# A change to a kernel

A Trainium2 kernel in Tile for eight cores. Each change is traced through the code before it is run; then its result is given, and at the end why.

## The inputs

From the reference program:

~~~python
D_MODEL = 1024
BATCH = 1
SEQ = 256
DEPTH = 2
CHUNK = 64
Q_BLOCK = 128
HEAD_DIM = 64
FOX_HEADS = 8
SB_HEADS = 8
FOX_WIDTH = FOX_HEADS * HEAD_DIM
SB_WIDTH = SB_HEADS * HEAD_DIM
BRANCH_WIDTH = FOX_WIDTH
N_BRANCHES = 2
IN_WIDTH = 3 * FOX_WIDTH + FOX_HEADS + 3 * SB_WIDTH + N_BRANCHES * D_MODEL
PEER_HEADS = 8
PEER_DK = 128
N_KEYS = 128
N_EXPERTS = N_KEYS * N_KEYS
PEER_TOPK = 16
PEER_BLOCK = 128
EPS = 1e-6
kernel_name = "hybrid_fox_stickbreak_peer_adaln"
_drawn_inputs = setup_float32
def setup_float32(seed: int = 0) -> dict:
    key = jax.random.key(0)
    ks = jax.random.split(key, 18)
    D = D_MODEL
    def nrm(k, shape, s):
        return jax.random.normal(k, shape, jnp.float32) * s
    return {
        "x": nrm(ks[0], (BATCH, SEQ, D), 1.0),
        "c": nrm(ks[1], (BATCH, D), 1.0),
        "ada_w": nrm(ks[2], (DEPTH, D, 6 * D), 0.5 * D ** -0.5),
        "ada_b": nrm(ks[3], (DEPTH, 6 * D), 0.02),
        "attn_norm": 1.0 + nrm(ks[4], (DEPTH, D), 0.02),
        "ffn_norm": 1.0 + nrm(ks[5], (DEPTH, D), 0.02),
        "w_in": nrm(ks[6], (DEPTH, D, IN_WIDTH), D ** -0.5),
        "fox_bf": jnp.linspace(1.0, 5.0, FOX_HEADS, dtype=jnp.float32)[None, :]
                  + nrm(ks[7], (DEPTH, FOX_HEADS), 0.1),
        "fox_q_gain": 1.0 + nrm(ks[8], (DEPTH, HEAD_DIM), 0.02),
        "fox_k_gain": 1.0 + nrm(ks[9], (DEPTH, HEAD_DIM), 0.02),
        "w_branch": nrm(ks[10], (DEPTH, N_BRANCHES, BRANCH_WIDTH, D), BRANCH_WIDTH ** -0.5),
        "w_out": nrm(ks[11], (DEPTH, D, D), D ** -0.5),
        "peer_wq": nrm(ks[12], (DEPTH, D, PEER_HEADS * PEER_DK), D ** -0.5),
        "peer_k1": nrm(ks[13], (DEPTH, PEER_HEADS, N_KEYS, PEER_DK // 2), (PEER_DK // 2) ** -0.5),
        "peer_k2": nrm(ks[14], (DEPTH, PEER_HEADS, N_KEYS, PEER_DK // 2), (PEER_DK // 2) ** -0.5),
        "peer_u": nrm(ks[15], (DEPTH, N_EXPERTS, D), D ** -0.5),
        "peer_v": nrm(ks[16], (DEPTH, N_EXPERTS, D), 1.0),
    }
def setup_float32(seed=0):
    import zlib
    import numpy as np
    out = dict(_drawn_inputs(seed))
    spreads = {}
    factors = {'attn_norm': 3.087, 'fox_q_gain': 5.63, 'fox_k_gain': 5.832}
    for name, (base, spread) in spreads.items():
        noise = np.random.default_rng([zlib.crc32(name.encode()), seed]).standard_normal(out[name].shape)
        drawn = base * np.exp(spread * noise) if base else spread * noise
        out[name] = __import__('jax').numpy.asarray(drawn.astype(out[name].dtype))
    for name, factor in factors.items():
        out[name] = (out[name] * factor).astype(out[name].dtype)
    return out
def setup_inputs():
    return {k: jnp.asarray(v).astype(jnp.bfloat16) for k, v in setup_float32(0).items()}
~~~

## The kernel

This version passes the check below. Lines that stand in the diff are not repeated here, as marked.

~~~python
import numpy as np
import concourse.bass as bass
import concourse.tile as tile
from concourse import mybir
ACT = mybir.ActivationFunctionType
ALU = mybir.AluOpType
AX = mybir.AxisListType
F32 = mybir.dt.float32
BF16 = mybir.dt.bfloat16
F16 = mybir.dt.float16
U32 = mybir.dt.uint32
I32 = mybir.dt.int32
# ... lines 13 to 21 stand in the diff
        "peer_v": (None, eight, None),
    }
def _constants():
    p = np.arange(128)
    ident = np.eye(128)
    foxmask = np.concatenate([np.zeros((128, 128)), np.where(p[None, :] > p[:, None], NEG, 0.0)], 1)
    tri = (p[:, None] <= p[None, :]).astype(np.float64)
    lneg = -(p[:, None] >= p[None, :]).astype(np.float64)
    strict = (p[:, None] < p[None, :]).astype(np.float64)
# ... lines 31 to 42 stand in the diff
        o += c.shape[1]
    return np.concatenate(cols, 1).astype(np.float32), offs
def kernel(tc, ins, outs):
    nc = tc.nc
    out = outs[0]
    pid = nc.partition_id()
    V, S, G, T = nc.vector, nc.scalar, nc.gpsimd, nc.tensor
    from contextlib import ExitStack
    with ExitStack() as es:
        cp = es.enter_context(tc.sbuf_pool(name="const", bufs=1))
        wp = es.enter_context(tc.sbuf_pool(name="w", bufs=1))
        st = es.enter_context(tc.sbuf_pool(name="st", bufs=2))
        wk = es.enter_context(tc.sbuf_pool(name="wk", bufs=1))
        sm = es.enter_context(tc.sbuf_pool(name="sm", bufs=2))
        ps = es.enter_context(tc.psum_pool(name="ps", bufs=1))
        def pst(shape, dt, tag, bufs):
            return ps.tile(shape, dt, name=tag, tag=tag, bufs=bufs)
        xown = wk.tile([128, 2, 128], BF16, name="xown", tag="xown")
        nc.sync.dma_start(out=xown[:], in_=ins["x"][0, :, bass.ds(pid * 128, 128)].rearrange("(a p) d -> p a d", p=128))
        cnp, offs = _constants()
        ctab = nc.inline_tensor(cnp)
        cf = cp.tile([128, cnp.shape[1]], F32, name="cf")
        nc.scalar.dma_start(out=cf[:], in_=ctab[:, :])
        def csl(i):
# ... lines 67 to 80 stand in the diff
        V.memset(negones_f[:], -1.0)
        invd = cp.tile([128, 8], F32, name="invd")
        V.memset(invd[:], 1.0 / 1024)
        inv64 = cp.tile([64, 64], F32, name="inv64")
# ... lines 85 to 111 stand in the diff
                nc.sync.dma_start(out=win[:, :, dst0:dst0 + n], in_=src[:, :, bass.ds(pid * n + off, n)])
            for g in range(2):
# ... lines 114 to 132 stand in the diff
        def load_u(l):
            uT = wp.tile([128, 8, 2048], BF16, name="uT", tag="uT")
            for c8 in range(8):
                un = st.tile([128, 2, 1024], BF16, name="un", tag="un", bufs=3)
                nc.sync.dma_start(out=un[:], in_=ins["peer_u"][l, c8 * 256:(c8 + 1) * 256, :].rearrange("(i p) d -> p i d", p=128))
                for dk in range(0, 8, 4):
                    pt = pst([128, 4, 256], BF16, "tr", 2)
                    for d4 in range(4):
                        for i in range(2):
                            T.transpose(pt[:, d4, i * 128:(i + 1) * 128],
                                        un[:, i, (dk + d4) * 128:(dk + d4 + 1) * 128], ident)
                    dst = uT[:, dk:dk + 4, c8 * 256:(c8 + 1) * 256]
                    if dk == 0:
                        V.tensor_copy(dst, pt[:])
                    else:
                        S.copy(dst, pt[:])
            return uT
        def load_v(l):
            v = wp.tile([128, 16, 1024], BF16, name="vw", tag="vw")
            for q in range(2):
                nc.sync.dma_start(out=v[:, q * 8:(q + 1) * 8, :],
                                  in_=ins["peer_v"][l, q * 1024:(q + 1) * 1024, :].rearrange("(i p) d -> p i d", p=128))
            return v
        def allgather(dst, src):
            with tc.collective(replica_groups=GROUPS, shared_outs=[dst], sems=1) as cc:
                inc = cc.remote_dma_broadcast_einops(dst, src, remote_sem=cc.sems[0], repeat="R p f -> S p R f")
                cc.wait_inc(cc.sems[0], 16, acquire=[dst])
        def alltoall(dst, src):
# ... lines 161 to 196 stand in the diff
        xres = wk.tile([128, 256], F32, name="xres", tag="xres", bufs=2)
        V.tensor_copy(xres[:], pt[:].rearrange("p a t -> p (a t)"))
        def split(l, name, tag, src):
            if l == 0:
                t = wk.tile([128, 2, 256], BF16, name=name, tag=tag)
                S.copy(t[:, 0, :], src)
                V.tensor_tensor(t[:, 1, :], src, t[:, 0, :], op=ALU.subtract)
            else:
                t = wk.tile([128, 1, 256], F16, name=name, tag=tag)
                V.tensor_copy(t[:, 0, :], src)
            return t
        def gather(l, name, src):
            P = 2 if l == 0 else 1
            t = wk.tile([128, 8, P, 256], BF16 if l == 0 else F16, name=name, tag="gat", bufs=2)
            allgather(t[:].rearrange("p r a f -> p r (a f)"), src[:].rearrange("p a f -> p (a f)"))
            return t
        def norm_mod(l, w2, xres):
            sq = wk.tile([128, 256], F32, name="sq", tag="r")
            V.tensor_tensor(sq[:], xres[:], xres[:], op=ALU.mult)
            pm = pst([128, 512], F32, "mm", 4)
            T.matmul(pm[0:1, 0:256], lhsT=invd[:, 0:1], rhs=sq[:], start=True, stop=True)
            part = wk.tile([1, 256], F32, name="part", tag="part")
            V.tensor_copy(part[:], pm[0:1, 0:256])
            parts = wk.tile([8, 256], F32, name="parts", tag="parts")
            with tc.collective(replica_groups=GROUPS, shared_outs=[parts[:]], sems=1) as cc:
                cc.remote_dma_broadcast_einops(parts[:], part[:], remote_sem=cc.sems[0], repeat="R p f -> S (R p) f")
                cc.wait_inc(cc.sems[0], 16, acquire=[parts[:]])
# ... lines 224 to 239 stand in the diff
            KP = [(k, a) for k in range(8) for a in range(P)]
            pqk = pst([128, 2, 256], F32, "mm", 4)
            for j in range(2):
                for k, a in KP:
                    T.matmul(pqk[:, j, :], lhsT=win[:, k, j * 128:(j + 1) * 128], rhs=h[:, k, a, :],
                             start=(k + a == 0), stop=(k == 7 and a == P - 1))
            pv = pst([128, 2, 256], F32, "mm", 4)
            for a in range(2):
                for k, b in KP:
                    T.matmul(pv[:, a, 0:129], lhsT=h[:, k, b, a * 128:(a + 1) * 128], rhs=win[:, k, 256:385],
                             start=(k + b == 0), stop=(k == 7 and b == P - 1))
            qk = wk.tile([128, 2, 256], F32, name="qk", tag="qk")
            S.mul(qk[64:128, 0, :], pqk[64:128, 0, :], 0.125)
            V.tensor_copy(qk[64:128, 1, :], pqk[64:128, 1, :])
            sq2 = wk.tile([64, 2, 256], F32, name="sq2", tag="sq2")
            S.square(sq2[:], pqk[0:64, :, :])
            pn = pst([128, 512], F32, "mm", 4)
            T.matmul(pn[0:64, :], lhsT=inv64[:], rhs=sq2[:].rearrange("p a t -> p (a t)"), start=True, stop=True)
            rq = wk.tile([64, 2, 256], F32, name="rq", tag="sq2")
            S.activation(rq[:].rearrange("p a t -> p (a t)"), pn[0:64, :], ACT.Ln, bias=epsc[0:64, 0:1])
            S.activation(rq[:], rq[:], ACT.Exp, scale=-0.5)
            gq = sm.tile([64, 2], F32, name="gq", tag="gq")
            V.tensor_scalar_mul(gq[:, 0:1], cols[0:64, 52 + l:53 + l], 0.125)
            V.tensor_copy(gq[:, 1:2], cols[0:64, 54 + l:55 + l])
            for j in range(2):
                V.scalar_tensor_tensor(qk[0:64, j, :], in0=pqk[0:64, j, :], scalar=gq[:, j:j + 1], in1=rq[:, j, :],
                                       op0=ALU.mult, op1=ALU.mult)
            vb = wk.tile([128, 2, 128], AD, name="vb", tag="vb")
            S.copy(vb[:], pv[:, :, 0:128])
            fu = sm.tile([128, 2], F32, name="fu", tag="fu")
            V.tensor_scalar(fu[:], pv[:, :, 128], bft[:, l:l + 1], -1.0, op0=ALU.add, op1=ALU.mult)
            fe = sm.tile([128, 2], F32, name="fe", tag="fe")
            V.tensor_scalar_min(fe[:], fu[:], 40.0)
            S.activation(fe[:], fe[:], ACT.Exp)
            S.activation(fe[:], fe[:], ACT.Ln, bias=1.0)
            nf = sm.tile([128, 2], F32, name="nf", tag="nf")
            V.tensor_tensor(nf[:], fu[:], fe[:], op=ALU.max)
# ... lines 277 to 283 stand in the diff
            V.tensor_scalar_min(az[:], pz[:, 0:384], 40.0)
            S.activation(az[:], az[:], ACT.Exp)
            S.activation(az[:], az[:], ACT.Ln, bias=1.0)
            sp = wk.tile([128, 384], F32, name="sp", tag="sp")
            V.tensor_tensor(sp[:], pz[:, 0:384], az[:], op=ALU.max)
            V.tensor_tensor(sp[:], sp[:], c_m01, op=ALU.mult)
            T.matmul(pz[:, 0:256], lhsT=c_lneg, rhs=sp[:, 0:256], start=False, stop=True, skip_group_check=True)
            T.matmul(pz[:, 128:256], lhsT=negones_f[:], rhs=sp[:, 256:384], start=False, stop=True, skip_group_check=True)
            T.matmul(pz[:, 256:384], lhsT=c_lneg, rhs=sp[:, 256:384], start=False, stop=True, skip_group_check=True)
# ... lines 293 to 299 stand in the diff
            T.matmul(pS0[:, 0:128], lhsT=ident, rhs=foxmask[:, 128:256], start=False, stop=True)
            T.matmul(pS[:, 128:384], lhsT=qk[0:64, 0, 128:256], rhs=qk[0:64, 1, :], start=True, stop=False)
            T.matmul(pS[:, 128:256], lhsT=nfb[:, 0, :], rhs=c_tri, start=False, stop=False, skip_group_check=True)
            T.matmul(pS[:, 256:384], lhsT=nfb[:, 0, :], rhs=ones_f[:], start=False, stop=False, skip_group_check=True)
            T.matmul(pS[:, 256:384], lhsT=nfb[:, 1, :], rhs=c_tri, start=False, stop=False, skip_group_check=True)
            T.matmul(pS[:, 128:384], lhsT=ident, rhs=foxmask, start=False, stop=True)
            pf = wk.tile([128, 384], AD, name="pf", tag="pf")
            nm = sm.tile([128, 2], F32, name="nm", tag="nm")
            ss = sm.tile([128, 2], F32, name="ss", tag="ss")
            for a, (lo, hi) in enumerate([(0, 128), (128, 384)]):
                pSa = pS if a else pS0
                V.tensor_reduce(nm[:, a:a + 1], pSa[:, lo:hi], axis=AX.X, op=ALU.max, negate=True)
                S.activation(pf[:, lo:hi], pSa[:, lo:hi], ACT.Exp, bias=nm[:, a:a + 1], accum_out=ss[:, a:a + 1])
            V.reciprocal(ss[:], ss[:])
            for a, (lo, hi) in enumerate([(0, 128), (128, 384)]):
                V.tensor_scalar_mul(pf[:, lo:hi], pf[:, lo:hi], ss[:, a:a + 1])
            ptf = pst([128, 3, 128], AD, "tr", 2)
            idt = csl(0) if l == 0 else ident16[:]
            T.transpose(ptf[:, 0, :], pf[:, 0:128], idt)
            T.transpose(ptf[:, 1, :], pf[:, 128:256], idt)
            T.transpose(ptf[:, 2, :], pf[:, 256:384], idt)
            pTf = wk.tile([128, 384], AD, name="pTf", tag="pTf")
            V.tensor_copy(pTf[:], ptf[:].rearrange("p a t -> p (a t)"))
            pyt = pst([128, 512], F32, "mm", 4)
            pyt2 = pst([128, 512], F32, "mm", 4)
            yT = wk.tile([128, 256], F32, name="yT", tag="yT")
            for g, (pp, pt) in enumerate([(pTf, pyt), (pTs, pyt2)]):
                sl = slice(64 * g, 64 * g + 64)
                T.matmul(pt[sl, 0:256], lhsT=vb[:, 0, sl], rhs=pp[:, 0:256], start=True, stop=True)
                T.matmul(pt[sl, 128:256], lhsT=vb[:, 1, sl], rhs=pp[:, 256:384], start=False, stop=True, skip_group_check=True)
                if g == 0:
                    V.tensor_copy(yT[sl, :], pt[sl, 0:256])
                else:
                    S.copy(yT[sl, :], pt[sl, 0:256])
            pg = pst([128, 2, 256], F32, "mm", 4)
            for g in range(2):
                for k, a in KP:
# ... lines 337 to 346 stand in the diff
            pbs = [pb0, pb1]
            for g in range(2):
                sl = slice(64 * g, 64 * g + 64)
                for hh, a in KP:
                    T.matmul(pbs[g][:, 0:256], lhsT=wb[sl, hh, :], rhs=yall[sl, hh, a, :],
                             start=(hh + a == 0), stop=(hh == 7 and a == P - 1))
            mg = gate
            V.tensor_tensor(mg[:, 0, :], pbs[0][:, 0:256], gate[:, 0, :], op=ALU.mult)
            V.tensor_tensor(mg[:, 1, :], pbs[1][:, 0:256], gate[:, 1, :], op=ALU.mult)
            V.tensor_tensor(mg[:, 0, :], mg[:, 0, :], mg[:, 1, :], op=ALU.add)
            mall = gather(l, "mall", split(l, "mp", "hp", mg[:, 0, :]))
            po = pst([128, 512], F32, "mm", 4)
            for k, a in KP:
                T.matmul(po[:, 0:256], lhsT=wo[:, k, :], rhs=mall[:, k, a, :], start=(k + a == 0), stop=(k == 7 and a == P - 1))
            xres2 = wk.tile([128, 256], F32, name="xres", tag="xres", bufs=2)
# ... lines 362 to 503 stand in the diff
        for a in range(2):
            T.transpose(pt[:, a, :], xb[:, a * 128:(a + 1) * 128], ident)
        xo = wk.tile([128, 256], BF16, name="xo", tag="xo")
        V.tensor_copy(xo[:], pt[:].rearrange("p a d -> p (a d)"))
        oall = wk.tile([128, 8, 256], BF16, name="oall", tag="gat", bufs=2)
        allgather(oall[:], xo[:])
        ov = oall[:].rearrange("p r (a d) -> p a r d", a=2)
        for a in range(2):
            nc.sync.dma_start(out=out[0, a * 128:(a + 1) * 128, :].rearrange("p (r d) -> p r d", r=8), in_=ov[:, a, :, :])
~~~

## The check

Each version is built for the chip and then run in the instruction-level simulator with its race detector on. The run must end, and the outputs must be finite and agree with the reference within bounds. A version can fail by a data race, a semaphore race, a deadlock, NaN or inf, wrong values, a read of memory that it has not written, or a refusal by the build. The simulator fills memory that was never written with NaN and refuses most reads of bytes that still belong to an earlier tile. Tile gives a tile its slot at its first write; tiles of one tag take their slots in the order in which the code first writes them, while other ready work may be reordered; a deadlock over slots is found when the kernel is built.

## Change 1, to the kernel above

~~~diff
--- before.py
+++ after.py
@@ -13,9 +13,14 @@
 GROUPS = [list(range(8))]
 EPS = 1e-6
 NEG = -1.0e30
+LOW = 400
 def input_shard_spec():
     eight = ("core_a", "core_b", "hbm")
     return {
+        "ada_w": (None, eight, None),
+        "peer_wq": (None, None, eight),
+        "peer_k1": (None, eight, None, None),
+        "peer_k2": (None, eight, None, None),
         "w_branch": (None, None, None, eight),
         "w_out": (None, None, eight),
         "peer_u": (None, eight, None),
@@ -31,12 +36,7 @@
     m01 = np.concatenate([strict, np.ones((128, 128)), strict], 1)
     mneg = np.where(m01 > 0, 0.0, NEG)
     iota16 = np.tile(np.arange(16), (128, 1))
-    h4 = p // 32
-    mask8 = np.zeros((128, 2, 8))
-    for hg in range(2):
-        mask8[p, hg, hg * 4 + h4] = 1.0
-    dsel = (p[:, None] % 32 == np.arange(32)[None, :]).astype(np.float64)
-    cols = [ident, foxmask, tri, lneg, m01, mneg, iota16, mask8.reshape(128, 16), dsel]
+    cols = [ident, foxmask, tri, lneg, m01, mneg, iota16]
     offs, o = [], 0
     for c in cols:
         offs.append((o, c.shape[1]))
@@ -67,14 +67,14 @@
             return cf[:, offs[i][0]:offs[i][0] + offs[i][1]]
         c_tri, c_lneg, c_m01, c_mneg = csl(2), csl(3), csl(4), csl(5)
         cbm = {}
-        for i in (0, 1, 6, 7, 8):
+        for i in (0, 1, 6):
             cbm[i] = cp.tile([128, offs[i][1]], BF16, name=f"cb{i}")
             V.tensor_copy(cbm[i][:], csl(i))
         def cbl(i):
             return cbm[i][:]
         ident16 = cp.tile([128, 128], F16, name="ident16")
         V.tensor_copy(ident16[:], csl(0))
-        ident, foxmask, iota16, mask8, dsel = cbl(0), cbl(1), cbl(6), cbl(7), cbl(8)
+        ident, foxmask, iota16 = cbl(0), cbl(1), cbl(6)
         ones_f = cp.tile([128, 128], F32, name="ones_f")
         V.memset(ones_f[:], 1.0)
         negones_f = cp.tile([128, 128], F32, name="negones_f")
@@ -85,27 +85,34 @@
         V.memset(inv64[:], 1.0 / 64)
         epsc = cp.tile([128, 1], F32, name="epsc")
         V.memset(epsc[:], EPS)
-        iotaE = cp.tile([128, 128, 8], BF16, name="iotaE")
-        G.iota(iotaE[:], pattern=[[1, 128], [0, 8]], base=0, channel_multiplier=0,
+        epsl = cp.tile([128, 1], F32, name="epsl")
+        V.memset(epsl[:], EPS)
+        def log_exp_table(after):
+            S.add_instruction(mybir.InstLoadActFuncSet(name=nc.get_next_instruction_name(), act_func_set_id=6,
+                                                       ins=[S.lower_ap(after)], outs=[S.lower_ap(epsl[:])]))
+        log_exp_table(epsl[:])
+        iotaE = cp.tile([128, 128, 16], BF16, name="iotaE")
+        G.iota(iotaE[:], pattern=[[1, 128], [0, 16]], base=0, channel_multiplier=0,
                allow_small_or_imprecise_dtypes=True)
         rows = cp.tile([64, 128], BF16, name="rows")
         V.memset(rows[:], 0.0)
-        nc.sync.dma_start(out=rows[0:12, :], in_=ins["ada_b"][:, :].rearrange("l (m q) -> (l m) q", q=1024)[:, bass.ds(pid * 128, 128)])
-        nc.sync.dma_start(out=rows[12:14, :], in_=ins["attn_norm"][:, bass.ds(pid * 128, 128)])
-        nc.sync.dma_start(out=rows[14:16, :], in_=ins["ffn_norm"][:, bass.ds(pid * 128, 128)])
-        nc.sync.dma_start(out=rows[44:52, :], in_=ins["c"][:, :].flatten().rearrange("(r p) -> r p", p=128))
-        nc.sync.dma_start(out=rows[52:54, 0:64], in_=ins["fox_q_gain"][:, :])
-        nc.sync.dma_start(out=rows[54:56, 0:64], in_=ins["fox_k_gain"][:, :])
+        rq_ = nc.scalar
+        rq_.dma_start(out=rows[44:45, :], in_=ins["c"][:, bass.ds(pid * 128, 128)])
+        rq_.dma_start(out=rows[0:12, :], in_=ins["ada_b"][:, :].rearrange("l (m q) -> (l m) q", q=1024)[:, bass.ds(pid * 128, 128)])
+        rq_.dma_start(out=rows[12:14, :], in_=ins["attn_norm"][:, bass.ds(pid * 128, 128)])
+        rq_.dma_start(out=rows[14:16, :], in_=ins["ffn_norm"][:, bass.ds(pid * 128, 128)])
+        rq_.dma_start(out=rows[52:54, 0:64], in_=ins["fox_q_gain"][:, :])
+        rq_.dma_start(out=rows[54:56, 0:64], in_=ins["fox_k_gain"][:, :])
         prow = pst([128, 64], BF16, "tr", 2)
         T.transpose(prow[:], rows[:], ident[0:64, 0:64])
         cols = cp.tile([128, 64], F32, name="cols")
         V.tensor_copy(cols[:], prow[:])
-        cin = cols[:, 44:52]
+        cin = cols[:, 44:45]
         bft = cp.tile([128, 2], BF16, name="bft")
         nc.sync.dma_start(out=bft[:], in_=ins["fox_bf"][:, bass.ds(pid, 1)].rearrange("l o -> (l o)").partition_broadcast(128))
         def load_w(l):
             w = {}
-            win = wp.tile([128, 8, 642], BF16, name="win", tag="win")
+            win = wp.tile([128, 8, 642], BF16, name="win", tag="win", bufs=2)
             src = ins["w_in"][l, :, :].rearrange("(k p) n -> p k n", p=128)
             for dst0, off, n in [(0, 0, 64), (64, 1544, 64), (128, 512, 64), (192, 2056, 64),
                                  (256, 1024, 64), (320, 2568, 64), (384, 1536, 1)]:
@@ -114,19 +121,23 @@
                 nc.sync.dma_start(out=win[:, :, 386 + 128 * g:386 + 128 * (g + 1)],
                                   in_=src[:, :, bass.ds(pid * 128 + (3080 + 1024 * g), 128)])
             w["win"] = win
-            wb = wp.tile([128, 8, 128], BF16, name="wb", tag="wb")
+            wb = wp.tile([128, 8, 128], BF16, name="wb", tag="wb", bufs=2)
             for g in range(2):
                 nc.sync.dma_start(out=wb[64 * g:64 * g + 64, :, :],
                                   in_=ins["w_branch"][l, g, :, :].rearrange("(h d) c -> d h c", d=64))
             w["wb"] = wb
-            wo = wp.tile([128, 8, 128], BF16, name="wo", tag="wo")
+            wo = wp.tile([128, 8, 128], BF16, name="wo", tag="wo", bufs=2)
             nc.sync.dma_start(out=wo[:], in_=ins["w_out"][l, :, :].rearrange("(k p) c -> p k c", p=128))
             w["wo"] = wo
-            kk = wp.tile([128, 8, 128], BF16, name="kk", tag="kk")
-            nc.sync.dma_start(out=kk[:, :, 0:64], in_=ins["peer_k1"][l, :, :, :].rearrange("h n d -> n h d"))
-            nc.sync.dma_start(out=kk[:, :, 64:128], in_=ins["peer_k2"][l, :, :, :].rearrange("h n d -> n h d"))
-            w["kk"] = kk
-            wq = wp.tile([128, 8, 1024], BF16, name="wq", tag="wq")
+            kk = wp.tile([128, 128], BF16, name="kk", tag="kk", bufs=2)
+            nc.sync.dma_start(out=kk[:, 0:64], in_=ins["peer_k1"][l, 0, :, :])
+            nc.sync.dma_start(out=kk[:, 64:128], in_=ins["peer_k2"][l, 0, :, :])
+            pk = pst([128, 4, 256], BF16, "tr", 2)
+            T.transpose(pk[:, 0, 0:128], kk[:], ident)
+            kT = wp.tile([128, 128], F32 if l == 0 else BF16, name="kT", tag="kT%d" % l)
+            S.copy(kT[:], pk[:, 0, 0:128])
+            w["kT"] = kT
+            wq = wp.tile([128, 8, 128], BF16, name="wq", tag="wq", bufs=2)
             nc.sync.dma_start(out=wq[:], in_=ins["peer_wq"][l, :, :].rearrange("(k p) c -> p k c", p=128))
             w["wq"] = wq
             return w
@@ -161,36 +172,41 @@
             with tc.collective(replica_groups=GROUPS, shared_outs=[dst], sems=1) as cc:
                 inc = cc.remote_dma_broadcast_einops(dst, src, remote_sem=cc.sems[0], rearrange="R p S f -> S p R f")
                 cc.wait_inc(cc.sems[0], 16, acquire=[dst])
-        ce = cp.tile([128, 8], F32, name="ce")
+        ce = cp.tile([128, 1], F32, name="ce")
         V.tensor_scalar(ce[:], cin, -1.0, 80.0, op0=ALU.mult, op1=ALU.min)
         S.activation(ce[:], ce[:], ACT.Exp)
         V.tensor_scalar_add(ce[:], ce[:], 1.0)
         V.reciprocal(ce[:], ce[:])
         V.tensor_tensor(ce[:], ce[:], cin, op=ALU.mult)
-        sc = cp.tile([128, 8, 2], BF16, name="sc")
-        V.tensor_copy(sc[:, :, 0], ce[:])
-        V.tensor_tensor(sc[:, :, 1], ce[:], sc[:, :, 0], op=ALU.subtract)
+        sc = cp.tile([128, 2], BF16, name="sc")
+        V.tensor_copy(sc[:, 0:1], ce[:])
+        V.tensor_tensor(sc[:, 1:2], ce[:], sc[:, 0:1], op=ALU.subtract)
         mine = cp.tile([128, 2, 6], F32, name="mine")
         amul = cp.tile([128, 2, 2], F32, name="amul")
-        def modulation(l):
-            pm = pst([128, 512], F32, "mm", 4)
-            for m2 in range(3):
-                aw = st.tile([128, 8, 256], BF16, name="aw", tag="un", bufs=3)
-                for m in range(2):
-                    nc.sync.dma_start(out=aw[:, :, m * 128:(m + 1) * 128],
-                                      in_=ins["ada_w"][l, :, bass.ds(pid * 128 + (m2 * 2 + m) * 1024, 128)].rearrange("(k p) n -> p k n", p=128))
-                for m in range(2):
-                    mm = m2 * 2 + m
-                    for k in range(8):
-                        T.matmul(pm[:, 2 * mm:2 * mm + 2], lhsT=aw[:, k, m * 128:(m + 1) * 128], rhs=sc[:, k, :],
-                                 start=(k == 0), stop=(k == 7))
-            pmv = pm[:, 0:12].rearrange("p (m a) -> p m a", a=2)
-            V.tensor_tensor(mine[:, l, :], pmv[:, :, 0], cols[:, 6 * l:6 * l + 6], op=ALU.add)
-            V.tensor_tensor(mine[:, l, :], mine[:, l, :], pmv[:, :, 1], op=ALU.add)
+        def load_ada(l):
+            aw = st.tile([128, 6144], BF16, name="aw", tag="aw", bufs=1)
+            nc.sync.dma_start(out=aw[:, 0:3072], in_=ins["ada_w"][l, :, 0:3072])
+            nc.sync.dma_start(out=aw[:, 3072:6144], in_=ins["ada_w"][l, :, 3072:6144])
+            return aw
+        def modulation(l, aw):
+            pm = pst([128, 8, 6, 2], F32, "mm", 4)
+            for m in range(6):
+                for r in range(8):
+                    j = m * 8 + r
+                    T.matmul(pm[:, r, m, :], lhsT=aw[:, j * 128:(j + 1) * 128], rhs=sc[:], start=True, stop=True)
+            mp = sm.tile([128, 8, 6], F32, name="mpart", tag="mpart")
+            S.copy(mp[:], pm[:, :, :, 0])
+            V.tensor_tensor(mp[:], mp[:], pm[:, :, :, 1], op=ALU.add)
+            mr = sm.tile([128, 8, 6], F32, name="mrecv", tag="mrecv")
+            alltoall(mr[:], mp[:])
+            V.tensor_reduce(mine[:, l, :], mr[:].rearrange("p r m -> p m r"), axis=AX.X, op=ALU.add)
+            V.tensor_tensor(mine[:, l, :], mine[:, l, :], cols[:, 6 * l:6 * l + 6], op=ALU.add)
             for w2 in range(2):
                 V.scalar_tensor_tensor(amul[:, l, w2:w2 + 1], in0=mine[:, l, 3 * w2 + 1:3 * w2 + 2], scalar=1.0,
                                        in1=cols[:, 12 + 2 * w2 + l:13 + 2 * w2 + l], op0=ALU.add, op1=ALU.mult)
-        modulation(0)
+        aw0 = load_ada(0)
+        Ws = [load_w(0)]
+        modulation(0, aw0)
         pt = pst([128, 2, 128], BF16, "tr", 2)
         for a in range(2):
             T.transpose(pt[:, a, :], xown[:, a, :], ident)
@@ -224,16 +240,20 @@
             pm2 = pst([128, 512], F32, "mm", 4)
             T.matmul(pm2[:, 0:256], lhsT=ones_f[0:8, :], rhs=parts[:], start=True, stop=True)
             r = wk.tile([128, 256], F32, name="r", tag="r")
-            S.activation(r[:], pm2[:, 0:256], ACT.Ln, bias=epsc[:, 0:1])
+            S.activation(r[:], pm2[:, 0:256], ACT.Ln, bias=epsl[:, 0:1])
             S.activation(r[:], r[:], ACT.Exp, scale=-0.5)
             V.tensor_tensor(r[:], xres[:], r[:], op=ALU.mult)
             V.tensor_scalar(r[:], r[:], amul[:, l, w2:w2 + 1], mine[:, l, 3 * w2:3 * w2 + 1], op0=ALU.mult, op1=ALU.add)
             return gather(l, "h", split(l, "hp", "hp", r[:]))
         for l in range(2):
-            W = load_w(l)
-            uT = load_u(l)
+            W = Ws[l]
+            with tc.high_priority(offset=-LOW):
+                uT = load_u(l)
             vw = load_v(l)
-            win, wb, wo, wq, kk = W["win"], W["wb"], W["wo"], W["wq"], W["kk"]
+            if l == 0:
+                aw1 = load_ada(1)
+                Ws.append(load_w(1))
+            win, wb, wo, wq, kT = W["win"], W["wb"], W["wo"], W["wq"], W["kT"]
             h = norm_mod(l, 0, xres)
             P = 2 if l == 0 else 1
             AD = F32 if l == 0 else F16
@@ -277,7 +297,7 @@
             nfb = wk.tile([128, 2, 128], F32, name="nfb", tag="nfb")
             for a in range(2):
                 V.tensor_scalar_mul(nfb[:, a, :], ones_f[:], nf[:, a:a + 1])
-            pz = pst([128, 512], F32, "az", 1)
+            pz = pst([128, 512], F32, "big", 2)
             T.matmul(pz[:, 0:256], lhsT=qk[64:128, 1, 0:128], rhs=qk[64:128, 0, :], start=True, stop=True)
             T.matmul(pz[:, 256:384], lhsT=qk[64:128, 1, 128:256], rhs=qk[64:128, 0, 128:256], start=False, stop=True, skip_group_check=True)
             az = wk.tile([128, 384], F32, name="az_s", tag="az_s")
@@ -293,7 +313,7 @@
             V.scalar_tensor_tensor(az[:], in0=pz[:, 0:384], scalar=0.0, in1=c_mneg, op0=ALU.min, op1=ALU.add)
             pTs = wk.tile([128, 384], AD, name="pTs", tag="pTs")
             S.activation(pTs[:], az[:], ACT.Exp)
-            pS = pst([128, 512], F32, "aS", 1)
+            pS = pst([128, 512], F32, "big", 2)
             pS0 = pst([128, 512], F32, "mm", 4)
             T.matmul(pS0[:, 0:128], lhsT=qk[0:64, 0, 0:128], rhs=qk[0:64, 1, 0:128], start=True, stop=False)
             T.matmul(pS0[:, 0:128], lhsT=nfb[:, 0, :], rhs=c_tri, start=False, stop=False)
@@ -337,10 +357,11 @@
                     T.matmul(pg[:, g, :], lhsT=win[:, k, 386 + 128 * g:386 + 128 * (g + 1)], rhs=h[:, k, a, :],
                              start=(k + a == 0), stop=(k == 7 and a == P - 1))
             gate = wk.tile([128, 2, 256], F32, name="gate", tag="gate")
-            V.tensor_scalar(gate[:], pg[:], -1.0, 80.0, op0=ALU.mult, op1=ALU.min)
+            V.tensor_scalar(gate[:], pg[:], -1.0, 40.0, op0=ALU.mult, op1=ALU.min)
             S.activation(gate[:], gate[:], ACT.Exp)
-            V.tensor_scalar_add(gate[:], gate[:], 1.0)
-            V.reciprocal(gate[:], gate[:])
+            S.activation(gate[:], gate[:], ACT.Ln, bias=1.0)
+            V.scalar_tensor_tensor(gate[:], in0=pg[:], scalar=-1.0, in1=gate[:], op0=ALU.mult, op1=ALU.max)
+            S.activation(gate[:], gate[:], ACT.Exp, scale=-1.0)
             yall = gather(l, "yall", split(l, "yp", "hp", yT[:]))
             pb0 = pst([128, 512], F32, "mm", 4)
             pb1 = pst([128, 512], F32, "mm", 4)
@@ -362,142 +383,142 @@
             V.scalar_tensor_tensor(xres2[:], in0=po[:, 0:256], scalar=mine[:, l, 2:3], in1=xres[:], op0=ALU.mult, op1=ALU.add)
             xres = xres2
             h = norm_mod(l, 1, xres)
-            hown = wk.tile([128, 8, P, 32], BF16 if l == 0 else F16, name="hown", tag="hown")
-            V.tensor_copy(hown[:].rearrange("p k a t -> p (k a) t"), h[:].rearrange("p k a t -> p (k a) t")[:, :, bass.ds(pid * 32, 32)])
-            kT = wk.tile([128, 8, 128], F32 if l == 0 else BF16, name="kT", tag="kT")
-            pk = pst([128, 8, 128], BF16, "tr", 2)
-            for hh in range(8):
-                T.transpose(pk[:, hh, :], kk[:, hh, :], ident)
-            S.copy(kT[:], pk[:])
-            pq = pst([128, 8, 32], F32, "mm", 4)
-            for hh in range(8):
-                for k, a in KP:
-                    T.matmul(pq[:, hh, :], lhsT=wq[:, k, hh * 128:(hh + 1) * 128], rhs=hown[:, k, a, :],
-                             start=(k + a == 0), stop=(k == 7 and a == P - 1))
-            qT = wk.tile([128, 8, 32], AD, name="qT", tag="qT")
-            S.copy(qT[:], pq[:])
-            X = wk.tile([128, 3, 2, 16], BF16, name="X", tag="X")
-            vv = wk.tile([128, 2, 2, 16], F32, name="vv", tag="vv")
-            ii = wk.tile([128, 2, 2, 16], U32, name="ii", tag="ii")
-            jj = wk.tile([128, 2, 16], U32, name="jj", tag="jj")
-            tv = wk.tile([128, 2, 16], F32, name="tv", tag="tv")
-            for hg in range(2):
-                psA = pst([128, 512], F32, "mm", 4)
-                psB = pst([128, 512], F32, "mm", 4)
+            pq = pst([128, 512], F32, "mm", 4)
+            for k, a in KP:
+                T.matmul(pq[:, 0:256], lhsT=wq[:, k, :], rhs=h[:, k, a, :], start=(k + a == 0), stop=(k == 7 and a == P - 1))
+            qT = wk.tile([128, 256], AD, name="qT", tag="qT")
+            S.copy(qT[:, 0:128], pq[:, 0:128])
+            V.tensor_copy(qT[:, 128:256], pq[:, 128:256])
+            scs = []
+            for tg in range(2):
+                psA = pst([128, 2, 256], F32, "mm", 4)
+                for f in range(2):
+                    sl = slice(64 * f, 64 * f + 64)
+                    T.matmul(psA[:, f, 0:128], lhsT=qT[sl, tg * 128:(tg + 1) * 128], rhs=kT[sl, :], start=True, stop=True)
                 sc2 = wk.tile([128, 2, 128], F32, name="sc2", tag="sc2", bufs=2)
-                for f, pp in enumerate([psA, psB]):
-                    sl = slice(64 * f, 64 * f + 64)
-                    for h4 in range(4):
-                        T.matmul(pp[32 * h4:32 * h4 + 32, 0:128], lhsT=qT[sl, hg * 4 + h4, :], rhs=kT[sl, hg * 4 + h4, :],
-                                 start=True, stop=True, tile_position=(64 * f, 32 * h4))
-                    S.copy(sc2[:, f, :], pp[:, 0:128])
-                tmp = wk.tile([128, 2, 128], F32, name="tmp", tag="tmp")
+                S.copy(sc2[:], psA[:, :, 0:128])
+                scs.append(sc2)
+            def choose(tg):
+                sc2 = scs[tg]
+                vv = wk.tile([128, 2, 16], F32, name="vv", tag="vv", bufs=2)
+                ii = wk.tile([128, 2, 16], U32, name="ii", tag="ii", bufs=2)
+                jj = wk.tile([128, 16], U32, name="jj", tag="jj", bufs=2)
+                tv = wk.tile([128, 16], F32, name="tv", tag="tv", bufs=2)
+                tmp = wk.tile([128, 2, 128], F32, name="tmp", tag="tmp", bufs=2)
                 for f in range(2):
-                    V.max(vv[:, hg, f, 0:8], sc2[:, f, :])
-                    V.match_replace(tmp[:, f, :], in_to_replace=vv[:, hg, f, 0:8], in_values=sc2[:, f, :], imm_value=-3.0e38)
-                    V.max(vv[:, hg, f, 8:16], tmp[:, f, :])
-                    V.max_index(ii[:, hg, f, 0:8], vv[:, hg, f, 0:8], sc2[:, f, :])
-                    V.max_index(ii[:, hg, f, 8:16], vv[:, hg, f, 8:16], tmp[:, f, :])
-                cand = wk.tile([128, 16, 16], F32, name="cand", tag="cand")
-                V.tensor_tensor(cand[:], vv[:, hg, 0, :].unsqueeze(2).to_broadcast([128, 16, 16]),
-                                vv[:, hg, 1, :].unsqueeze(1).to_broadcast([128, 16, 16]), op=ALU.add)
+                    V.max(vv[:, f, 0:8], sc2[:, f, :])
+                    V.match_replace(tmp[:, f, :], in_to_replace=vv[:, f, 0:8], in_values=sc2[:, f, :], imm_value=-3.0e38)
+                    V.max(vv[:, f, 8:16], tmp[:, f, :])
+                    V.max_index(ii[:, f, 0:8], vv[:, f, 0:8], sc2[:, f, :])
+                    V.max_index(ii[:, f, 8:16], vv[:, f, 8:16], tmp[:, f, :])
+                cand = wk.tile([128, 16, 16], F32, name="cand", tag="cand", bufs=2)
+                V.tensor_tensor(cand[:], vv[:, 0, :].unsqueeze(2).to_broadcast([128, 16, 16]),
+                                vv[:, 1, :].unsqueeze(1).to_broadcast([128, 16, 16]), op=ALU.add)
                 cf2 = cand[:].rearrange("p a b -> p (a b)")
-                cnd2 = wk.tile([128, 256], F32, name="cnd2", tag="tmp")
-                V.max(tv[:, hg, 0:8], cf2)
-                V.match_replace(cnd2[:], in_to_replace=tv[:, hg, 0:8], in_values=cf2, imm_value=-3.0e38)
-                V.max(tv[:, hg, 8:16], cnd2[:])
-                V.max_index(jj[:, hg, 0:8], tv[:, hg, 0:8], cf2)
-                V.max_index(jj[:, hg, 8:16], tv[:, hg, 8:16], cnd2[:])
-            j12 = wk.tile([128, 2, 2, 16], U32, name="j12", tag="j12")
-            V.tensor_single_scalar(j12[:, :, 0, :], jj[:], 4, op=ALU.logical_shift_right)
-            V.tensor_single_scalar(j12[:, :, 1, :], jj[:], 15, op=ALU.bitwise_and)
-            j12f = wk.tile([128, 4, 16], BF16, name="j12f", tag="j12f")
-            V.tensor_copy(j12f[:], j12[:].rearrange("p a b c -> p (a b) c"))
-            iif = wk.tile([128, 4, 16], BF16, name="iif", tag="iif")
-            V.tensor_copy(iif[:], ii[:].rearrange("p a b c -> p (a b) c"))
-            oh = wk.tile([128, 4, 16, 16], BF16, name="oh", tag="oh")
-            for z in range(4):
-                V.tensor_tensor(oh[:, z, :, :], j12f[:, z, :].unsqueeze(2).to_broadcast([128, 16, 16]),
-                                iota16.unsqueeze(1).to_broadcast([128, 16, 16]), op=ALU.is_equal)
-                V.tensor_tensor(oh[:, z, :, :], oh[:, z, :, :], iif[:, z, :].unsqueeze(1).to_broadcast([128, 16, 16]), op=ALU.mult)
-            ef = wk.tile([128, 4, 16], F32, name="ef", tag="ef")
-            V.tensor_reduce(ef[:], oh[:], axis=AX.X, op=ALU.add)
-            for f in range(2):
-                V.tensor_copy(X[:, f, :, :], ef[:].rearrange("p (a b) c -> p a b c", b=2)[:, :, f, :])
-            ge = wk.tile([128, 2, 16], F32, name="ge", tag="ge")
-            gs = sm.tile([128, 2], F32, name="gs", tag="gs")
-            for hg in range(2):
-                V.tensor_scalar(ge[:, hg, :], tv[:, hg, :], tv[:, hg, 0:1], None, op0=ALU.subtract)
-            S.activation(ge[:], ge[:], ACT.Exp)
-            V.tensor_reduce(gs[:], ge[:], axis=AX.X, op=ALU.add)
-            V.reciprocal(gs[:], gs[:])
-            for hg in range(2):
-                V.tensor_scalar_mul(X[:, 2, hg, :], ge[:, hg, :], gs[:, hg:hg + 1])
-            pe = pst([128, 3, 32], F32, "mm", 4)
-            Y = wk.tile([128, 3, 2, 8, 16], BF16, name="Y", tag="Y")
-            for f in range(3):
-                for hg in range(2):
-                    V.tensor_tensor(Y[:, f, hg, :, :], X[:, f, hg, :].unsqueeze(1).to_broadcast([128, 8, 16]),
-                                    mask8[:, hg * 8:(hg + 1) * 8].unsqueeze(2).to_broadcast([128, 8, 16]), op=ALU.mult)
-                    T.matmul(pe[:, f, :], lhsT=Y[:, f, hg, :, :].rearrange("p a b -> p (a b)"), rhs=dsel,
-                             start=(hg == 0), stop=(hg == 1))
-            eT = wk.tile([128, 3, 32], BF16, name="eT", tag="eT")
-            V.tensor_copy(eT[:], pe[:])
-            Gs = wk.tile([128, 128, 32], F16, name="Gs", tag="Gs")
-            for hf in range(4):
-                ts_ = slice(8 * hf, 8 * hf + 8)
-                oA = wk.tile([128, 128, 8], BF16, name="oA", tag="oA")
-                oB = wk.tile([128, 128, 8], BF16, name="oB", tag="oB")
-                V.tensor_tensor(oB[:], iotaE[:], eT[:, 1, ts_].unsqueeze(1).to_broadcast([128, 128, 8]), op=ALU.is_equal)
-                V.tensor_tensor(oA[:], iotaE[:], eT[:, 0, ts_].unsqueeze(1).to_broadcast([128, 128, 8]), op=ALU.is_equal)
-                V.tensor_tensor(oA[:], oA[:], eT[:, 2, ts_].unsqueeze(1).to_broadcast([128, 128, 8]), op=ALU.mult)
-                for t4 in range(2):
+                cnd2 = wk.tile([128, 256], F32, name="cnd2", tag="tmp", bufs=2)
+                V.max(tv[:, 0:8], cf2)
+                V.match_replace(cnd2[:], in_to_replace=tv[:, 0:8], in_values=cf2, imm_value=-3.0e38)
+                V.max(tv[:, 8:16], cnd2[:])
+                V.max_index(jj[:, 0:8], tv[:, 0:8], cf2)
+                V.max_index(jj[:, 8:16], tv[:, 8:16], cnd2[:])
+                X = wk.tile([128, 3, 16], BF16, name="X", tag="X", bufs=2)
+                ge = sm.tile([128, 16], F32, name="ge", tag="ge")
+                gs = sm.tile([128, 2], F32, name="gs", tag="gs")
+                V.tensor_scalar_mul(gs[:, 1:2], tv[:, 0:1], -1.0)
+                S.activation(ge[:], tv[:], ACT.Exp, bias=gs[:, 1:2], accum_out=gs[:, 0:1])
+                j12 = wk.tile([128, 2, 16], U32, name="j12", tag="j12", bufs=2)
+                V.tensor_single_scalar(j12[:, 0, :], jj[:], 4, op=ALU.logical_shift_right)
+                V.tensor_single_scalar(j12[:, 1, :], jj[:], 15, op=ALU.bitwise_and)
+                j12f = wk.tile([128, 2, 16], BF16, name="j12f", tag="j12f", bufs=2)
+                V.tensor_copy(j12f[:], j12[:])
+                iif = wk.tile([128, 2, 16], BF16, name="iif", tag="iif", bufs=2)
+                V.tensor_copy(iif[:], ii[:])
+                oh = wk.tile([128, 2, 16, 16], BF16, name="oh", tag="oh", bufs=2)
+                for z in range(2):
+                    V.tensor_tensor(oh[:, z, :, :], j12f[:, z, :].unsqueeze(2).to_broadcast([128, 16, 16]),
+                                    iota16.unsqueeze(1).to_broadcast([128, 16, 16]), op=ALU.is_equal)
+                    V.tensor_tensor(oh[:, z, :, :], oh[:, z, :, :], iif[:, z, :].unsqueeze(1).to_broadcast([128, 16, 16]), op=ALU.mult)
+                ef = wk.tile([128, 2, 16], F32, name="ef", tag="ef", bufs=2)
+                V.tensor_reduce(ef[:], oh[:], axis=AX.X, op=ALU.add)
+                V.tensor_copy(X[:, 0:2, :], ef[:])
+                V.reciprocal(gs[:, 0:1], gs[:, 0:1])
+                V.tensor_scalar_mul(X[:, 2, :], ge[:], gs[:, 0:1])
+                pX = pst([128, 3, 128], F32, "mm", 4)
+                for f in range(3):
+                    T.matmul(pX[0:16, f, :], lhsT=X[:, f, :], rhs=ident, start=True, stop=True)
+                xs = wk.tile([16, 8, 3, 16], BF16, name="xs", tag="xs", bufs=2)
+                S.copy(xs[:].rearrange("j s f t -> j f s t"), pX[0:16, :, :].rearrange("j f (s t) -> j f s t", s=8))
+                eT = wk.tile([128, 3, 16], BF16, name="eT", tag="eT", bufs=2)
+                with tc.collective(replica_groups=GROUPS, shared_outs=[eT[:]], sems=1) as cc:
+                    cc.remote_dma_broadcast_einops(eT[:].rearrange("p f t -> p (f t)"), xs[:].rearrange("j s f t -> j s (f t)"),
+                                                   remote_sem=cc.sems[0], rearrange="R j S f -> S (R j) f")
+                    cc.wait_inc(cc.sems[0], 16, acquire=[eT[:]])
+                return eT
+            def spread(tg, eT):
+                oA = wk.tile([128, 128, 16], BF16, name="oA", tag="oA")
+                oB = wk.tile([128, 128, 16], BF16, name="oB", tag="oB")
+                def bc(f):
+                    return eT[:, f, :].unsqueeze(1).to_broadcast([128, 128, 16])
+                V.tensor_tensor(oB[:], iotaE[:], bc(1), op=ALU.is_equal)
+                V.tensor_tensor(oA[:], iotaE[:], bc(0), op=ALU.is_equal)
+                V.tensor_tensor(oA[:], oA[:], bc(2), op=ALU.mult)
+                Gs = wk.tile([128, 128, 16], F16, name="Gs", tag="Gs", bufs=2)
+                for t4 in range(4):
                     pG = pst([128, 4, 128], F32, "mm", 4)
                     for t in range(4):
                         T.matmul(pG[:, t, :], lhsT=oB[:, :, t4 * 4 + t], rhs=oA[:, :, t4 * 4 + t], start=True, stop=True)
-                    t0 = hf * 8 + t4 * 4
-                    dst = Gs[:, :, t0:t0 + 4].rearrange("p e t -> p t e")
+                    dst = Gs[:, :, t4 * 4:t4 * 4 + 4].rearrange("p e t -> p t e")
                     if t4 % 2 == 0:
                         V.tensor_copy(dst, pG[:])
                     else:
                         S.copy(dst, pG[:])
-            Gr = wk.tile([128, 8, 512], F16, name="Gr", tag="Gr")
-            alltoall(Gr[:], Gs[:].rearrange("p (s i) t -> p s (i t)", s=8))
-            act = wk.tile([128, 16, 256], BF16, name="act", tag="act")
+                Gr = wk.tile([128, 8, 256], F16, name="Gr", tag="Gr", bufs=2)
+                alltoall(Gr[:], Gs[:].rearrange("p (s i) t -> p s (i t)", s=8))
+                return Gr
+            eTs = [choose(0), choose(1)]
+            Grs = [spread(0, eTs[0])]
+            act = wk.tile([128, 2, 8, 16, 16], BF16, name="act", tag="act")
             for i2 in range(8):
-                pH = pst([128, 2, 256], F32, "mm", 4)
+                pH = pst([128, 2, 256], F32, "big", 2)
                 for d in range(2):
                     i = i2 * 2 + d
                     for k in range(8):
                         T.matmul(pH[:, d, :], lhsT=uT[:, k, i * 128:(i + 1) * 128], rhs=h[:, k, 0, :],
                                  start=(k == 0), stop=(k == 7))
-                S.activation(act[:, i2 * 2:i2 * 2 + 2, :], pH[:], ACT.Gelu)
-            grv = Gr[:].rearrange("p r (i t) -> p r i t", i=16)
-            for i in range(16):
-                av = act[:, i, :].rearrange("p (r t) -> p r t", r=8)
-                V.tensor_tensor(av, av, grv[:, :, i, :], op=ALU.mult)
-            ys = wk.tile([128, 8, 256], BF16, name="ys", tag="ys")
-            for d2 in range(4):
-                py = pst([128, 2, 256], F32, "mm", 4)
-                for d in range(2):
-                    dk = d2 * 2 + d
-                    for i in range(16):
-                        T.matmul(py[:, d, :], lhsT=vw[:, i, dk * 128:(dk + 1) * 128], rhs=act[:, i, :],
+                for a in range(2):
+                    S.activation(act[:, a, :, 2 * i2:2 * i2 + 2, :].rearrange("p r d t -> p d r t"),
+                                 pH[:, :, a * 128:(a + 1) * 128].rearrange("p d (r t) -> p d r t", r=8), ACT.Gelu)
+            if l == 0:
+                log_exp_table(act[:, 1, 7, 15, 0:1])
+            xres2 = wk.tile([128, 256], F32, name="xres", tag="xres", bufs=2)
+            for tg in range(2):
+                if tg == 1:
+                    Grs.append(spread(1, eTs[1]))
+                grv = Grs[tg][:].rearrange("p r (i t) -> p r i t", i=16)
+                for q in range(4):
+                    av = act[:, tg, :, q * 4:(q + 1) * 4, :].rearrange("p r i t -> p r (i t)")
+                    V.tensor_tensor(av, av, grv[:, :, q * 4:(q + 1) * 4, :].rearrange("p r i t -> p r (i t)"), op=ALU.mult)
+                ys = wk.tile([128, 1024], BF16, name="ys", tag="ys", bufs=2)
+                pys = []
+                for dh in range(2):
+                    py = pst([128, 512], F32, "big", 2)
+                    pys.append(py)
+                for i in range(16):
+                    for dh in range(2):
+                        T.matmul(pys[dh][:], lhsT=act[:, tg, :, i, :], rhs=vw[:, i, dh * 512:(dh + 1) * 512],
                                  start=(i == 0), stop=(i == 15))
-                if d2 % 2 == 0:
-                    V.tensor_copy(ys[:, d2 * 2:d2 * 2 + 2, :], py[:])
-                else:
-                    S.copy(ys[:, d2 * 2:d2 * 2 + 2, :], py[:])
-            yr = wk.tile([128, 8, 256], BF16, name="yr", tag="gat", bufs=2)
-            alltoall(yr[:], ys[:])
-            pr = pst([128, 512], F32, "mm", 4)
-            for r in range(8):
-                T.matmul(pr[:, 0:256], lhsT=ident, rhs=yr[:, r, :], start=(r == 0), stop=(r == 7))
-            xres2 = wk.tile([128, 256], F32, name="xres", tag="xres", bufs=2)
-            V.scalar_tensor_tensor(xres2[:], in0=pr[:, 0:256], scalar=mine[:, l, 5:6], in1=xres[:], op0=ALU.mult, op1=ALU.add)
+                V.tensor_copy(ys[:, 0:512], pys[0][:])
+                S.copy(ys[:, 512:1024], pys[1][:])
+                yr = wk.tile([128, 8, 128], BF16, name="yr", tag="yr", bufs=2)
+                alltoall(yr[:], ys[:].rearrange("p (s d) -> p s d", s=8))
+                pr = pst([128, 512], F32, "mm", 4)
+                for r in range(8):
+                    T.matmul(pr[:, 0:128], lhsT=yr[:, r, :], rhs=ident, start=(r == 0), stop=(r == 7))
+                ts_ = slice(tg * 128, (tg + 1) * 128)
+                V.scalar_tensor_tensor(xres2[:, ts_], in0=pr[:, 0:128], scalar=mine[:, l, 5:6], in1=xres[:, ts_], op0=ALU.mult, op1=ALU.add)
             xres = xres2
             if l == 0:
-                modulation(1)
+                modulation(1, aw1)
         xb = wk.tile([128, 256], BF16, name="xb", tag="xb")
         V.tensor_copy(xb[:], xres[:])
         pt = pst([128, 2, 128], BF16, "tr", 2)
~~~

### Trace

1. Hunks in order.
- Spec: shards `ada_w` on rows, `peer_wq` on columns, `peer_k1` and `peer_k2` on heads.
- Constants: `mask8` and `dsel` go.
- Setup: `epsl`, a table load, `iotaE` doubled, `rows` loaded on the scalar queue, `cin` one column.
- `load_w`: `win`, `wb`, `wo`, `kk`, `wq` get `bufs=2`; `kT` is built here through tag "tr".
- Modulation: tag "aw" (6144 columns), partial products, an `alltoall`.
- Layer head: `uT` at low priority, layer 1 weights loaded in layer 0.
- PSUM: "az" and "aS" become "big" with two slots.
- Gate: Exp/Ln form.
- PEER: `pq`, one `psA` per token group, `choose`, a collective into `eT`, `spread`, per-group `Gr`, `ys`, `yr`.

2. Are the shards indexed correctly? `ada_w` is 128 rows per core, so `aw` is [128, 6144] and matches `cin`, loaded by `ins["c"][:, bass.ds(pid * 128, 128)]` into row 44. Chunk j = m*8+r starts at column m*1024+r*128: j = 0 goes to core 0, j = 20 (m=2, r=4) to core 4, j = 47 (m=5, r=7) to core 7. The `alltoall` and the reduction over r finish the sum. `wq` is [1024, 128] and `ins["peer_k1"][l, 0, :, :]` is the local head. These indices agree.

3. Modulation PSUM: `pm` is 96 floats, 384 bytes. Each of 48 matmuls has `start=True` on its own two columns; clearing bits leaves data, and no column is accumulated again. `S.copy` reads column 0 and the add reads column 1 as its only PSUM input. Legal.

4. Is `epsl` written before use? `V.memset(epsl[:], EPS)` precedes `log_exp_table(epsl[:])`, which names it as input and output. The later load takes `act[:, 1, 7, 15, 0:1]`, covered by the i2=7, a=1 Gelu write. What the builder does with a hand-made table load is not printed; no verdict rests on it.

5. Gate arithmetic: with u = -x, the lines give ln(1+exp(min(u, 40))), then max(u, that), then exp of the negative. For u=100 this is exp(-100); for u=0 it is 0.5. `in0=pg[:]` is the only PSUM input and `pg` stays live until then. Finite and right.

6. PEER indices. `xs[j, s, f, t]` goes to `eT[(R j), f, t]`: 8*16 = 128 partitions. Token tg*128+s*16+t belongs to core s. In `spread`, t4 = 0, 1, 3 fill t = 0..3, 4..7, 12..15. `Gs` is split by `(s i)`, key1 = s*16+i, matching shards of 2048 experts. `act[:, a, :, 2*i2:2*i2+2, :]` fills i = 0,1, then 6,7 at i2=3, and 14,15 last. `lhsT=yr[:, r, :]` with the identity transposes each block while summing. The values follow the old meaning.

7. PSUM slots: "tr" 2, "mm" 4, "big" 2, eight banks. `pz` and `pS` take both big slots; eight `pH` rotate; two `py` then take slots released by Gelu reads. Their first writes at i=0 are in code order dh=0, dh=1. No cycle appears.

8. Can `aw1` block the weights? Its slot waits for the modulation(0) matmuls, which depend only on `aw0` and `sc`. `uT` of layer 1 waits for the last `pH` matmul of layer 0. Neither needs the later DMA.

9. `psA`: f=0 uses partitions 0:64, f=1 uses 64:128, through `T.matmul(psA[:, f, 0:128], lhsT=qT[sl, ...], rhs=kT[sl, :], ...)`. [128, 2, 256] F32 is 2048 bytes, exactly one bank. Is anything between the two writes? Nothing waits between them. The Trainium skill's PSUM page says different row tiles may not access one PSUM bank at the same time and that software must keep them apart. The removed code had `psA` and `psB`, one per f. Queue order does not separate row tiles, so this is a bank conflict if the program reaches execution.

10. Does the new SBUF set fit? All tags are printed, so bytes per partition can be added, with small tiles padded to 32.
- wp: win 2*10272 = 20544; wb 4096; wo 4096; kk 512; kT0 512; kT1 256; wq 4096; uT 32768; vw 32768. Sum 99648.
- st: un 3*4096 = 12288; aw 12288. Sum 24576.
- const: cf 1424*4 = 5696; three bf16 copies 800; ident16 256; ones and negones 1024; invd 32; inv64 256; epsc and epsl 64; iotaE 4096; rows and cols 512; bft, ce, sc, mine, amul 192. Sum 12928.
- Subtotal 137152.

11. wk continues the sum.
- gat 16384, xres 2048, hp 1024, sq2 2048, qk 2048, az_s and sp 3072, nfb 1024, pf/pTf/pTs 4608, vb and yT 2048, gate 2048, r 1024, xown 512, qT 1024: 38912.
- sc2, tmp, cand 6144; oh 2048; oA and oB 8192; Gs 2*4096; Gr 2*4096; act 8192; ys and yr 8192; xs 1536: 50688.
- Small tiles (vv, ii, jj, tv, X, j12, j12f, iif, ef, eT, part, parts, xb, xo): 4992.
- wk 94592; sm about 1344.
- Total 137152 + 94592 + 1344 = 233088 bytes.

12. Which limit applies? The skill's SBUF page gives 224 KiB physical per partition, about 208 KiB usable after the descriptor scratch: 229376 and 212992 bytes. The total is about 20,000 over the usable size and 3712 over the physical one.

13. Cross-check on the old version with the same counting: wp 98336, st 12288, const 11136, wk 89600, sm 448, total 211808. That is about 1,200 under the roughly 208 KiB usable, so the count is consistent with a passing build. The growth comes from "aw" 12288, `yr` 4096, larger `oA`/`oB` 4096, `iotaE` 2048 and `xs` 1536, with the doubled `win` offset mainly by the smaller `wq` and `kT`. Tags of one pool keep their own slots and none of these pools closes before the kernel ends.

14. Weighing: the index changes, gate, slots and collectives hold. Two faults stand. The space fault is met while the kernel is built and depends on no schedule; the shared `psA` bank would be met only in a run. The forecast is a refusal by the build for lack of SBUF space, with the bank conflict as the second candidate should the allocator fit the tiles by some reuse not shown.

Verdict before the run: the build refuses it (chance of passing: 14 in 100).

### Result

The version was refused by the build.

~~~text
AssertionError: matmul: the stationary operand (lhsT) lowers to [[4096, 128], [256, 8], [1, 16]], which must be a [K, M] pattern with exactly one free dimension (got 3 dims including the partition dim); slice or rearrange lhsT so its free dims merge (the compiler back end: "RHS AP can only have one free dimension")
~~~

## Trying a fix

The message rejects a stationary operand with pattern [[4096, 128], [256, 8], [1, 16]]. Its three pairs match `lhsT=act[:, tg, :, i, :]`: `act` is [128, 2, 8, 16, 16], so its row has 4096 elements, r steps 16*16 = 256 over 8, and t steps 1 over 16. Between two values of r lie the 16 values of i, so r and t cannot merge; one free dim would need r to step 16. Change 1 set this off by declaring `act` with r outside i. The old slice `act[:, i, :]` served as the moving operand.

A repair can make the 128 tokens of one group and one i contiguous. Storing i outside the tokens at the tile does this without a copy; the Gelu output, the table load's operand and the multiply by `grv` must follow. The multiply then goes by r, which keeps two free dims. The other changed stationary slices (`aw`, `X`, `oB`, `yr`, `wq`, `qT`, `kk`) already have one free dim.

~~~diff
--- before.py
+++ after.py
@@ -478,5 +478,5 @@
             eTs = [choose(0), choose(1)]
             Grs = [spread(0, eTs[0])]
-            act = wk.tile([128, 2, 8, 16, 16], BF16, name="act", tag="act")
+            act = wk.tile([128, 2, 16, 128], BF16, name="act", tag="act")
             for i2 in range(8):
                 pH = pst([128, 2, 256], F32, "big", 2)
@@ -487,8 +487,7 @@
                                  start=(k == 0), stop=(k == 7))
                 for a in range(2):
-                    S.activation(act[:, a, :, 2 * i2:2 * i2 + 2, :].rearrange("p r d t -> p d r t"),
-                                 pH[:, :, a * 128:(a + 1) * 128].rearrange("p d (r t) -> p d r t", r=8), ACT.Gelu)
+                    S.activation(act[:, a, 2 * i2:2 * i2 + 2, :], pH[:, :, a * 128:(a + 1) * 128], ACT.Gelu)
             if l == 0:
-                log_exp_table(act[:, 1, 7, 15, 0:1])
+                log_exp_table(act[:, 1, 15, 112:113])
             xres2 = wk.tile([128, 256], F32, name="xres", tag="xres", bufs=2)
             for tg in range(2):
@@ -496,7 +495,7 @@
                     Grs.append(spread(1, eTs[1]))
                 grv = Grs[tg][:].rearrange("p r (i t) -> p r i t", i=16)
-                for q in range(4):
-                    av = act[:, tg, :, q * 4:(q + 1) * 4, :].rearrange("p r i t -> p r (i t)")
-                    V.tensor_tensor(av, av, grv[:, :, q * 4:(q + 1) * 4, :].rearrange("p r i t -> p r (i t)"), op=ALU.mult)
+                for r in range(8):
+                    av = act[:, tg, :, r * 16:(r + 1) * 16]
+                    V.tensor_tensor(av, av, grv[:, r, :, :], op=ALU.mult)
                 ys = wk.tile([128, 1024], BF16, name="ys", tag="ys", bufs=2)
                 pys = []
@@ -506,5 +505,5 @@
                 for i in range(16):
                     for dh in range(2):
-                        T.matmul(pys[dh][:], lhsT=act[:, tg, :, i, :], rhs=vw[:, i, dh * 512:(dh + 1) * 512],
+                        T.matmul(pys[dh][:], lhsT=act[:, tg, i, :], rhs=vw[:, i, dh * 512:(dh + 1) * 512],
                                  start=(i == 0), stop=(i == 15))
                 V.tensor_copy(ys[:, 0:512], pys[0][:])
~~~

Each `act[:, tg, i, :]` now lowers to 128 elements at step 1, and element r*16+t still holds the same token, so the refusal should go and the values stay. The tile keeps its 8192 bytes per partition. Two risks may have been hidden: step 10 and 11 count 233088 bytes against about 212992 usable, and the two row tiles in `psA` share one bank. The space total weighs most against passing. Chance of passing: 32 in 100.

The patched version was refused by the build.

~~~text
ValueError: Not enough space for pool "wk" with 92.375 kb per partition, max_allocated=0 in MemoryType.SB. There was 73.90625 kb per partition left
Pool allocated at kernel.py:55
~~~

### A second try, on top of the first

The first cause was right: the `lhsT` refusal is gone, and the space fault of steps 10 to 12 now shows. "wk" needs 92.375 kb, 94592 bytes, as step 11 counts; 73.90625 kb, 75680 bytes, are left. It is 18912 short, and `sm` needs about 1344 more. Change 1 set this off with its own tag "aw" and added buffers.

The patch gives back 21504 bytes: 12288 by putting `aw` in the slot of `uT`, 4096 by returning `yr` to "gat", 4096 and 1024 by single `Gs` and `cand`. `load_ada(1)` moves behind the last `pH` matmul, where `uT` is free, so the slot's order is aw0, uT0, aw1, uT1. Step 9's separate hazard, two row tiles in one bank of `psA`, is mended too, with one PSUM tile per f.

~~~diff
--- before.py
+++ after.py
@@ -185,5 +185,5 @@
         amul = cp.tile([128, 2, 2], F32, name="amul")
         def load_ada(l):
-            aw = st.tile([128, 6144], BF16, name="aw", tag="aw", bufs=1)
+            aw = wp.tile([128, 6144], BF16, name="aw", tag="uT")
             nc.sync.dma_start(out=aw[:, 0:3072], in_=ins["ada_w"][l, :, 0:3072])
             nc.sync.dma_start(out=aw[:, 3072:6144], in_=ins["ada_w"][l, :, 3072:6144])
@@ -252,5 +252,4 @@
             vw = load_v(l)
             if l == 0:
-                aw1 = load_ada(1)
                 Ws.append(load_w(1))
             win, wb, wo, wq, kT = W["win"], W["wb"], W["wo"], W["wq"], W["kT"]
@@ -392,10 +391,11 @@
             scs = []
             for tg in range(2):
-                psA = pst([128, 2, 256], F32, "mm", 4)
-                for f in range(2):
+                psA = pst([128, 512], F32, "mm", 4)
+                psB = pst([128, 512], F32, "mm", 4)
+                sc2 = wk.tile([128, 2, 128], F32, name="sc2", tag="sc2", bufs=2)
+                for f, pp in enumerate([psA, psB]):
                     sl = slice(64 * f, 64 * f + 64)
-                    T.matmul(psA[:, f, 0:128], lhsT=qT[sl, tg * 128:(tg + 1) * 128], rhs=kT[sl, :], start=True, stop=True)
-                sc2 = wk.tile([128, 2, 128], F32, name="sc2", tag="sc2", bufs=2)
-                S.copy(sc2[:], psA[:, :, 0:128])
+                    T.matmul(pp[:, 0:128], lhsT=qT[sl, tg * 128:(tg + 1) * 128], rhs=kT[sl, :], start=True, stop=True)
+                    S.copy(sc2[:, f, :], pp[:, 0:128])
                 scs.append(sc2)
             def choose(tg):
@@ -412,5 +412,5 @@
                     V.max_index(ii[:, f, 0:8], vv[:, f, 0:8], sc2[:, f, :])
                     V.max_index(ii[:, f, 8:16], vv[:, f, 8:16], tmp[:, f, :])
-                cand = wk.tile([128, 16, 16], F32, name="cand", tag="cand", bufs=2)
+                cand = wk.tile([128, 16, 16], F32, name="cand", tag="cand")
                 V.tensor_tensor(cand[:], vv[:, 0, :].unsqueeze(2).to_broadcast([128, 16, 16]),
                                 vv[:, 1, :].unsqueeze(1).to_broadcast([128, 16, 16]), op=ALU.add)
@@ -463,5 +463,5 @@
                 V.tensor_tensor(oA[:], iotaE[:], bc(0), op=ALU.is_equal)
                 V.tensor_tensor(oA[:], oA[:], bc(2), op=ALU.mult)
-                Gs = wk.tile([128, 128, 16], F16, name="Gs", tag="Gs", bufs=2)
+                Gs = wk.tile([128, 128, 16], F16, name="Gs", tag="Gs")
                 for t4 in range(4):
                     pG = pst([128, 4, 128], F32, "mm", 4)
@@ -490,4 +490,5 @@
             if l == 0:
                 log_exp_table(act[:, 1, 15, 112:113])
+                aw1 = load_ada(1)
             xres2 = wk.tile([128, 256], F32, name="xres", tag="xres", bufs=2)
             for tg in range(2):
@@ -509,5 +510,5 @@
                 V.tensor_copy(ys[:, 0:512], pys[0][:])
                 S.copy(ys[:, 512:1024], pys[1][:])
-                yr = wk.tile([128, 8, 128], BF16, name="yr", tag="yr", bufs=2)
+                yr = wk.tile([128, 8, 128], BF16, name="yr", tag="gat", bufs=2)
                 alltoall(yr[:], ys[:].rearrange("p (s d) -> p s d", s=8))
                 pr = pst([128, 512], F32, "mm", 4)
~~~

"wk" falls by 9216 to 85376 bytes, and `aw` leaves 12288 more for it: 87968. That leaves 2592 for `sm`, counted at 1344. Each shared slot is reused only after its earlier tile's last use in code order, so no cycle is expected. The open risks are left-out `sm` tiles, the hand-made table load and a race in a collective over the reused `gat` or `Gs` slots. Chance of passing: 66 in 100.

The patched version passed the check.

The run confirms that both refusals are gone; the patched version was not run on a chip. The patch cures both faults. It gives up the early load of `aw1`, delays `uT` behind the modulation matmuls, and drops the second slots of `Gs` and `cand`. By the same count, the second slots of `ys` and `xs` with one of `tmp` or `oh` would also give room instead of `Gs`. The second try names left-out `sm` tiles as a risk, but none is left out: every `sm` tile stands in the printed code and diff, and together they take the 1344 bytes counted. No run tested the `psA` split by itself, or any one saving by itself.

## Why change 1 failed

The deciding rule comes from the first message: the stationary operand of a matmul must be a [K, M] pattern with one free dimension. Before the change `vw` was stationary there, and `act` was the moving operand.

The second rule is that every slot of every tag counts, and the pools stand open together. What the earlier pools take is gone for "wk", and "sm" must still fit behind it. The Trainium skill's SBUF page gives about 208 KiB of 224 KiB per partition as usable. By step 13's count the old version kept about 1,200 bytes below that. Its `aw` tiles shared the tag "un" and its `yr` shared "gat", so neither took space of its own.

On a chip. The build refuses this version, so no program exists and nothing reaches a chip.

The trace in hindsight. The verdict, a refusal by the build, was right, but the first message was not the one forecast: no step lowered `act[:, tg, :, i, :]`. Step 6 checked which values the tile holds, not how it is read as a stationary operand. Step 14 is false in "Two faults stand", since there was a third, which the build met first.

The space fault was real and hidden behind it. Steps 10 to 12 hold in substance, and step 11's figure for wk is exact to the byte. For the earlier pools 75680 bytes were left, where 212992 less the subtotal of 137152 gives 75840. The count is thus 160 bytes off there, which changes nothing.

Step 9 is settled by no run. No version with the shared `psA` bank reached execution, and the patched version has one PSUM tile per f. By the skill's rule the shared bank was a hazard on a chip.

To carry over. When a change swaps a matmul's operands or reorders a tile that becomes lhsT, write out the slice's step and count pairs and check that its free dims merge into one. A refusal can hide another: keep a recounted space total as a live fault until a build gets past it.
